# A change to a kernel

A Trainium2 kernel in Tile for eight cores. Each change is traced through the code before it is run; then its result is given, and at the end why.

## The inputs

From the reference program:

~~~python
D_MODEL = 1024
BATCH = 1
SEQ = 256
DEPTH = 2
HEAD_DIM = 64
A_HEADS = 4
MOBA_BLOCK = 256
MOBA_TOPK = 3
MOBA_Q_CHUNK = 128
B_HEADS = 8
B_KV_HEADS = 2
WINDOW = 128
C_HEADS = 4
SB_Q_BLOCK = 128
MEM_LEN = 256
X_HEADS = 4
X_HEAD_DIM = 128
D_FF = 2816
N_EXPERTS = 8
TOP_K = 2
D_FF_EXPERT = 3584
ROPE_THETA = 10000.0
EPS = 1e-6
N_BRANCH = 3
A_W = A_HEADS * HEAD_DIM
B_QW = B_HEADS * HEAD_DIM
B_KVW = B_KV_HEADS * HEAD_DIM
C_W = C_HEADS * HEAD_DIM
X_W = X_HEADS * X_HEAD_DIM
IN_W = 3 * A_W + B_QW + 2 * B_KVW + 3 * C_W + N_BRANCH * D_MODEL
N_DENSE = (DEPTH + 1) // 2
N_MOE = DEPTH // 2
kernel_name = "hybrid_moba_swa_stickbreak_gated_moe"
F32 = jnp.float32
_drawn_inputs = setup_float32
def setup_float32(seed: int = 0) -> dict:
    key = jax.random.key(0)
    ks = jax.random.split(key, 24)
    def w(k, shape, fan_in):
        return jax.random.normal(k, shape, F32) * (fan_in ** -0.5)
    def gain(k, shape):
        return 1.0 + 0.02 * jax.random.normal(k, shape, F32)
    return {
        "x": jax.random.normal(ks[0], (BATCH, SEQ, D_MODEL), F32),
        "mem": jax.random.normal(ks[1], (BATCH, MEM_LEN, D_MODEL), F32),
        "norm_mix": gain(ks[2], (DEPTH, D_MODEL)),
        "w_in": w(ks[3], (DEPTH, D_MODEL, IN_W), D_MODEL),
        "w_proj_a": w(ks[4], (DEPTH, A_W, D_MODEL), A_W),
        "w_proj_b": w(ks[5], (DEPTH, B_QW, D_MODEL), B_QW),
        "w_proj_c": w(ks[6], (DEPTH, C_W, D_MODEL), C_W),
        "w_mix_out": w(ks[7], (DEPTH, D_MODEL, D_MODEL), D_MODEL),
        "sinks": 0.5 * jax.random.normal(ks[8], (DEPTH, B_HEADS), F32),
        "norm_cross": gain(ks[9], (DEPTH, D_MODEL)),
        "norm_mem": gain(ks[10], (DEPTH, D_MODEL)),
        "w_xq": w(ks[11], (DEPTH, D_MODEL, X_W), D_MODEL),
        "w_xkv": w(ks[12], (DEPTH, D_MODEL, 2 * X_W), D_MODEL),
        "w_xo": w(ks[13], (DEPTH, X_W, D_MODEL), X_W),
        "norm_ffn": gain(ks[14], (DEPTH, D_MODEL)),
        "ffn_gate": w(ks[15], (N_DENSE, D_MODEL, D_FF), D_MODEL),
        "ffn_up": w(ks[16], (N_DENSE, D_MODEL, D_FF), D_MODEL),
        "ffn_down": w(ks[17], (N_DENSE, D_FF, D_MODEL), D_FF),
        "moe_router": w(ks[18], (N_MOE, D_MODEL, N_EXPERTS), D_MODEL),
        "moe_gate": w(ks[19], (N_MOE, N_EXPERTS, D_MODEL, D_FF_EXPERT), D_MODEL),
        "moe_up": w(ks[20], (N_MOE, N_EXPERTS, D_MODEL, D_FF_EXPERT), D_MODEL),
        "moe_down": w(ks[21], (N_MOE, N_EXPERTS, D_FF_EXPERT, D_MODEL), D_FF_EXPERT),
        "final_norm": gain(ks[22], (D_MODEL,)),
    }
def setup_float32(seed=0):
    import zlib
    import numpy as np
    out = dict(_drawn_inputs(seed))
    spreads = {}
    factors = {'sinks': 4.112,
     'norm_cross': 4.447,
     'norm_mem': 2.782,
     'final_norm': 7.996,
     'norm_ffn': 2.719}
    for name, (base, spread) in spreads.items():
        noise = np.random.default_rng([zlib.crc32(name.encode()), seed]).standard_normal(out[name].shape)
        drawn = base * np.exp(spread * noise) if base else spread * noise
        out[name] = jnp.asarray(drawn.astype(out[name].dtype))
    for name, factor in factors.items():
        out[name] = (out[name] * factor).astype(out[name].dtype)
    return out
def setup_inputs():
    return {k: jnp.asarray(v).astype(jnp.bfloat16) for k, v in setup_float32(0).items()}
~~~

## The kernel

This version passes the check below. Parts that the changes do not touch are left out, as marked.

~~~python
import numpy as np
import concourse.bass as bass
from concourse import mybir
BF = mybir.dt.bfloat16
F32 = mybir.dt.float32
F16 = mybir.dt.float16
ACT = mybir.ActivationFunctionType
OP = mybir.AluOpType
AX = mybir.AxisListType
GROUPS = [list(range(8))]
EPS = 1e-6
NEG = -1e30
def input_shard_spec():
    c8 = ("core_a", "core_b", "hbm")
    return {
        "x": (None, c8, None),
        "ffn_gate": (None, None, c8),
        "ffn_up": (None, None, c8),
        "ffn_down": (None, c8, None),
        "moe_gate": (None, c8, None, None),
        "moe_up": (None, c8, None, None),
        "moe_down": (None, c8, None, None),
    }
# ... lines 24 to 51 left out
def kernel(tc, ins, outs):
# ... lines 53 to 63 left out
    V, S, G, PE, SP = nc.vector, nc.scalar, nc.gpsimd, nc.tensor, nc.sync
    sp_pid = nc.sync.partition_id()
# ... lines 66 to 74 left out
    with ExitStack() as es:
# ... lines 76 to 79 left out
        banks = list(range(8))
        turn = [0]
        def ps(name="ps", bank=None):
            if bank is None:
                bank = banks[turn[0] % len(banks)]
                turn[0] += 1
            return pp.tile([128, 512], F32, name=name, tag="b%d" % bank)
        def wt_(shape, name, offset):
            return wp.tile(shape, BF, name=name, tag=name, offset=offset)
        loads = []
        def wdma(out, in_):
            i = SP.dma_start(out=out, in_=in_)
            if len(loads) >= 3:
                tc.add_manual_dep(i.ins, loads[-3].ins.name, mybir.DependencyInfo(mybir.DependencyClass.Sync, mybir.DependencyReason.DATA), reason="bounded queue")
            loads.append(i)
        def job(f, *a):
            f(*a)
        x_tok = ap.tile([32, 1024], BF, name="x_tok", tag="mm")
        SP.dma_start(out=x_tok[:], in_=ins["x"][0])
        ip = cp.tile([128, 256], F16, name="ip")
        SP.dma_start(out=ip[:], in_=d_ip[:])
        I16, PERM = ip[:, 0:128], ip[:, 128:256]
        A = nc.scalar
        grow = cp.tile([72, 128], BF, name="grow")
# ... lines 104 to 106 left out
        W = {}
        def alloc_layer(l):
            W["qkv", l] = wt_([128, 8, 9, 64], "wqkv%d" % l, 0)
            W["gate", l] = wt_([128, 8, 384], "wgate%d" % l, 9216)
            W["proj", l] = wt_([128, 8, 1024], "wproj%d" % l, 16384)
            W["mix", l] = wt_([128, 8, 1024], "wmix%d" % l, 32768)
            W["xq", l] = wt_([128, 8, 512], "wxq%d" % l, 49152)
            W["wo", l] = wt_([128, 4, 1024], "wo%d" % l, 57344)
            W["xkv", l] = wt_([128, 8, 2, 128], "wxkv%d" % l, 65536)
        def q_qkv(l, order):
            w = ins["w_in"][l].rearrange("(k p) n -> p k n", p=128)
            offs = [0 + sp_h2 * 64, 256 + sp_h2 * 64, 768 + sp_pid * 64, 1280 + sp_h4 * 64,
                    1536 + sp_h2 * 64, 1792 + sp_h2 * 64, 512 + sp_h2 * 64, 1408 + sp_h4 * 64,
                    2048 + sp_h2 * 64]
            for j in order:
                job(lambda j=j: wdma(W["qkv", l][:, :, j, :], w[:, :, bass.ds(offs[j], 64)]))
        def q_gate(l):
            w = ins["w_in"][l].rearrange("(k p) n -> p k n", p=128)
            for h in range(4):
                job(lambda h=h: wdma(W["gate", l][:, 2 * h:2 * h + 2], w[:, 2 * h:2 * h + 2, bass.ds(2304 + sp_pid * 384, 384)]))
        def q_rows(key, l, src, k0, kn, step):
            v = src.rearrange("(k p) n -> p k n", p=128)
            for k in range(0, kn, step):
                job(lambda k=k: wdma(W[key, l][:, k0 + k:k0 + k + step], v[:, k:k + step, :]))
        def q_proj(l):
            q_rows("proj", l, ins["w_proj_b"][l], 2, 4, 1)
            q_rows("proj", l, ins["w_proj_a"][l], 0, 2, 1)
            q_rows("proj", l, ins["w_proj_c"][l], 6, 2, 1)
        def q_mix(l):
            q_rows("mix", l, ins["w_mix_out"][l], 0, 8, 1)
        def q_xq(l):
            q_rows("xq", l, ins["w_xq"][l], 0, 8, 2)
        def q_wo(l):
            q_rows("wo", l, ins["w_xo"][l], 0, 4, 1)
        def q_xkv(l):
            src = ins["w_xkv"][l].rearrange("(k p) n -> p k n", p=128)
            for i in range(2):
                job(lambda i=i: wdma(W["xkv", l][:, :, i, :], src[:, :, bass.ds(512 * i + sp_h2 * 128, 128)]))
        alloc_layer(0)
        rp = cp.tile([128, 2, 256], F32, name="rp")
        mk = cp.tile([128, 512], BF, name="mk")
        mbt = [cp.tile([128, 386], BF, name="mb%d" % l) for l in range(2)]
        mem_tok = ap.tile([128, 2, 1024], BF, name="mem_tok", tag="rec")
        q_qkv(0, (2, 3, 4, 5, 0, 1, 6, 7, 8))
        A.dma_start(out=rp[:], in_=d_rope[:].rearrange("p (a n) -> p a n", a=2))
        for l in range(2):
            A.dma_start(out=mbt[l][:], in_=d_mb[:])
            for c in (128, 385):
                A.dma_start(out=mbt[l][:, c:c + 1], in_=ins["sinks"][l:l + 1, bass.ds(a_pid, 1)].broadcast_to((128, 1)))
        SP.dma_start(out=mk[:], in_=d_mask[bass.ds(sp_half, 1)].rearrange("a p n -> (a p) n"))
        q_gate(0)
        wdma(mem_tok[:], ins["mem"][0].rearrange("(m p) d -> p m d", p=128))
        q_proj(0)
        q_mix(0)
        q_xq(0)
        q_xkv(0)
        q_wo(0)
        wfg = wt_([128, 8, 2, 352], "wfg", 69632)
        wfd = wt_([128, 3, 1024], "wfd", 80896)
        for i, nm in enumerate(("ffn_gate", "ffn_up")):
            for h in range(2):
                job(lambda i=i, nm=nm, h=h: wdma(wfg[:, 4 * h:4 * h + 4, i, :], ins[nm][0].rearrange("(k p) n -> p k n", p=128)[:, 4 * h:4 * h + 4]))
        job(lambda: wdma(wfd[:, 0:2, :], ins["ffn_down"][0, 0:256, :].rearrange("(k p) n -> p k n", p=128)))
        job(lambda: wdma(wfd[0:96, 2, :], ins["ffn_down"][0, 256:352, :]))
        wr = cp.tile([128, 8, 8], BF, name="wr")
        job(lambda: wdma(wr[:], ins["moe_router"][0].rearrange("(k p) n -> p k n", p=128)))
        spots = [87040 + 8192 * i for i in range(5)] + [69632, 77824] + [8192 * i for i in range(8)]
        mw = {}
        def moe_alloc(i):
            c, w = i // 3, i % 3
            mw[i] = wt_([128, 4, 1024] if w == 2 else [128, 8, 512], "mw%d" % i, spots[i % 15])
        def q_moe(i):
            c, w = i // 3, i % 3
            cs = slice(c * 512, (c + 1) * 512)
            if w == 2:
                src = ins["moe_down"][0, 0, cs, :].rearrange("(k p) n -> p k n", p=128)
                for h in range(4):
                    job(lambda h=h: wdma(mw[i][:, h:h + 1], src[:, h:h + 1]))
            else:
                src = ins[("moe_gate", "moe_up")[w]][0, 0, :, cs].rearrange("(k p) n -> p k n", p=128)
                for h in range(4):
                    job(lambda h=h: wdma(mw[i][:, 2 * h:2 * h + 2], src[:, 2 * h:2 * h + 2]))
        tri = cp.tile([32, 32], F16, name="tri")
        SP.dma_start(out=tri[:], in_=d_moe[:, 0:32])
        shift = cp.tile([32, 224], F16, name="shift")
        SP.dma_start(out=shift[:], in_=d_moe[:, 32:256])
        iota = cp.tile([128, 256], F32, name="iota")
        G.iota(iota[:], pattern=[[1, 256]], base=0, channel_multiplier=0, allow_small_or_imprecise_dtypes=True)
        islot = cp.tile([128, 2], F32, name="islot")
        G.iota(islot[:], pattern=[[128, 2]], base=0, channel_multiplier=1, allow_small_or_imprecise_dtypes=True)
        ones = cp.tile([128, 128], BF, name="ones")
        V.memset(ones[:], 1.0)
        ones32 = cp.tile([128, 128], F32, name="ones32")
        V.memset(ones32[:], 1.0)
        ones16 = cp.tile([128, 128], F16, name="ones16")
        V.memset(ones16[:], 1.0)
        pw = cp.tile([128, 32], F32, name="pw")
        G.memset(pw[:], -0.5)
        obuf = cp.tile([128, 8, 2, 32], F16, name="obuf")
        G.memset(obuf[:], 0.0)
        cbuf = cp.tile([128, 8, 32], F16, name="cbuf")
# ... lines 208 to 210 left out
        gn = cp.tile([128, 9, 8], F32, name="gn")
        V.tensor_copy(gn[:].rearrange("p a b -> p (a b)"), pgn[:, 0:72])
        gains = {nm: gn[:, 2 * i:2 * i + 2, :] for i, nm in enumerate(("norm_mix", "norm_cross", "norm_mem", "norm_ffn"))}
        gfin = gn[:, 8, :]
        def exchange(dst, src, **pat):
            with tc.collective(replica_groups=GROUPS, shared_outs=[dst], sems=1) as cc:
                (r,) = cc.sems
                inc = cc.remote_dma_broadcast_einops(dst, src, remote_sem=r, **pat)
                cc.wait_inc(r, inc, acquire=[dst])
        def exchange2(d1, s1, p1, d2, s2, p2):
            with tc.collective(replica_groups=GROUPS, shared_outs=[d1, d2], sems=2) as cc:
                r1, r2 = cc.sems
                i1 = cc.remote_dma_broadcast_einops(d1, s1, remote_sem=r1, **p1)
                i2 = cc.remote_dma_broadcast_einops(d2, s2, remote_sem=r2, **p2)
                cc.wait_inc(r1, i1, acquire=[d1])
                cc.wait_inc(r2, i2, acquire=[d2])
        GATHER = dict(repeat="R p f -> S p R f")
        A2A = dict(rearrange="R p S f -> S p R f")
        def allgather(dst, src):
            exchange(dst, src, repeat="R p f -> S p R f")
        def alltoall(dst, src):
            exchange(dst, src, rearrange="R p S f -> S p R f")
        def square(xt, tag):
            sq = ap.tile([128, 8, 32], BF, name="sq" + tag, tag="sq")
            S.activation(sq[:], xt, ACT.Square)
            return sq
        def rstd_from(sq, tag, mul=1.0):
            p = ps()
            for k in range(8):
                PE.matmul(p[0:32, 0:1], sq[:, k, :], ones[:, 0:1], start=(k == 0), stop=(k == 7))
            v = ap.tile([32, 1], F32, name="v" + tag, tag="v")
            V.tensor_scalar(v[:], p[0:32, 0:1], mul / 1024, mul * EPS, OP.mult, OP.add)
            r = ap.tile([32, 1], F32, name="r" + tag, tag="r")
            G.tensor_tensor(r[:], v[:], pw[0:32, 0:1], OP.pow)
            def finish():
                dg = ap.tile([32, 32], F32, name="rd" + tag, tag="rd")
                V.tensor_scalar(dg[:], I16[0:32, 0:32], r[:], None, OP.mult)
                p2 = ps()
                PE.matmul(p2[:, 0:32], ones32[0:32, :], dg[:], start=True, stop=True)
                return p2[:, 0:32]
            return r, finish
        def norm(xt, g, out, tag):
            sq = square(xt, tag)
            xg = ap.tile([128, 8, 32], F32, name="xg" + tag, tag="xg")
            V.tensor_tensor(xg[:], xt, g.unsqueeze(2).to_broadcast([128, 8, 32]), OP.mult)
            r = rstd_from(sq, tag)[1]()
            V.tensor_tensor(out, xg[:], r.unsqueeze(1).to_broadcast([128, 8, 32]), OP.mult)
        def warm(src, n):
            p = ps("warm")
            for _ in range(n):
                PE.matmul(p[:, 0:256], I16, src, start=True, stop=True)
        def repack(h4, tag):
            hp = ap.tile([128, 8, 256], F16, name="hp" + tag, tag="hp")
            for m in range(2):
                i = V.tensor_copy(hp[:, :, m * 128:(m + 1) * 128].rearrange("p k (r t) -> p k r t", t=32),
                              h4[:, 4 * m:4 * m + 4].rearrange("p r k t -> p k r t"))
            return hp, i
        def transpose_in(tok, tag):
            p = ps()
            for k in range(8):
                PE.matmul(p[:, k * 32:(k + 1) * 32], tok[:, k * 128:(k + 1) * 128], I16[0:32, 0:32], start=True, stop=True)
            t = cp.tile([128, 8, 32], F32, name="xT" + tag, tag="xres", bufs=2)
            V.tensor_copy(t[:].rearrange("p k t -> p (k t)"), p[:, 0:256])
            return t
        def flat(t):
            return t[:].rearrange("p a b -> p (a b)")
        es.enter_context(tc.manual_schedule(engines={mybir.EngineType.PE, mybir.EngineType.Activation, mybir.EngineType.DVE}))
        x0 = transpose_in(x_tok, "x")
        h = ap.tile([128, 8, 32], F16, name="h", tag="h")
        norm(x0[:], gains["norm_mix"][:, 0, :], h[:], "m0")
        hall = ap.tile([128, 8, 8, 32], F16, name="hall", tag="hall")
        allgather(hall[:].rearrange("p r k t -> p r (k t)"), flat(h))
        warm(flat(h), 13)
        mem = {}
        kv = {}
        def mem_prep():
            mT = cp.tile([128, 8, 256], BF, name="mT")
# ... lines 288 to 293 left out
            msq = ap.tile([128, 8, 256], BF, name="msq", tag="send")
# ... lines 295 to 299 left out
            rv = ap.tile([128, 2], F32, name="rvm", tag="rvm")
            V.tensor_scalar(rv[:], pms[:, 0:2], 1.0 / 1024, EPS, OP.mult, OP.add)
            rmem = cp.tile([128, 258], F32, name="rmem")
            G.tensor_tensor(rmem[:, 256:258], rv[:], pw[:, 0:2], OP.pow)
            rdg = ap.tile([128, 2, 128], F32, name="rdg", tag="th")
# ... lines 305 to 310 left out
        def mem_split(l):
            mT = mem["T"]
            mhi = ap.tile([128, 8, 256], BF, name="mhi%d" % l, tag="mhi")
            mlo = ap.tile([128, 8, 256], BF, name="mlo%d" % l, tag="mlo")
            for k in range(8):
                g = gains["norm_mem"][:, l, k:k + 1]
                S.activation(mhi[:, k], mT[:, k], ACT.Copy, scale=g)
                V.scalar_tensor_tensor(mlo[:, k], mT[:, k], g, mhi[:, k], OP.mult, OP.subtract)
            mem["hi"], mem["lo"] = mhi, mlo
        def mem_mm(l):
            wkv = W["xkv", l]
            rmem = mem["r"]
            mhi, mlo = mem["hi"], mem["lo"]
            p = ps()
            for i, z in enumerate((mhi, mlo)):
                for k in range(8):
                    PE.matmul(p[:, 0:256], wkv[:, k, 0, :], z[:, k, :], start=(i == 0 and k == 0), stop=(i == 1 and k == 7))
            kx = cp.tile([128, 256], F32, name="kx%d" % l)
            V.tensor_tensor(kx[:], p[:, 0:256], rmem[:, 0:256], OP.mult)
            mem["kx"] = kx
        def mem_vx(l):
            wkv = W["xkv", l]
            rmem = mem["r"]
            kx, mhi, mlo = mem["kx"], mem["hi"], mem["lo"]
            vx = cp.tile([128, 2, 128], F16, name="vx%d" % l)
            p2 = ps()
            for m in range(2):
                for i, z in enumerate((mhi, mlo)):
                    for k in range(8):
                        PE.matmul(p2[:, m * 128:(m + 1) * 128], z[:, k, m * 128:(m + 1) * 128], wkv[:, k, 1, :], start=(i == 0 and k == 0), stop=(i == 1 and k == 7))
                S.activation(vx[:, m, :], p2[:, m * 128:(m + 1) * 128], ACT.Copy, scale=rmem[:, 256 + m:257 + m])
            return kx, vx
        def split_gain(xt, g, tag):
            xg = ap.tile([128, 8, 32], F32, name="xs" + tag, tag="xg")
            V.tensor_tensor(xg[:], xt[:], g.unsqueeze(2).to_broadcast([128, 8, 32]), OP.mult)
            hi = ap.tile([128, 8, 32], BF, name="xhi" + tag, tag="xhi")
            S.copy(hi[:], xg[:])
            lo = ap.tile([128, 8, 32], BF, name="xlo" + tag, tag="xlo")
            V.tensor_tensor(lo[:], xg[:], hi[:], OP.subtract)
            return xg, hi, lo
        dm = cp.tile([128, 1], F32, name="dm")
        def dummy(f, src):
            S.activation(dm[0:src.shape[0]], src, f)
        def softmax_T(p, lo, hi, keytiles, tag, bank, scale=1.0):
            n = hi - lo
            nm = ap.tile([128, 1], F32, name="nm" + tag, tag="nm" + tag)
            V.tensor_reduce(nm[:], p[:, lo:hi], AX.X, OP.max, negate=True)
            e = ap.tile([128, n], F16, name="e" + tag, tag="e" + tag)
            sm = ap.tile([128, 1], F32, name="sm" + tag, tag="sm" + tag)
            S.activation(e[:], p[:, lo:hi], ACT.Exp, bias=nm[:], scale=1.0, accum_out=sm[:])
            rv = ap.tile([128, 1], F32, name="rv" + tag, tag="rv" + tag)
            V.reciprocal(rv[:], sm[:])
            dg = ap.tile([128, 128], F16, name="dg" + tag, tag="dg" + tag)
            V.tensor_scalar(dg[:], I16, rv[:], None, OP.mult)
            for i in range(keytiles):
                PE.matmul(bank[:, i * 128:(i + 1) * 128], e[:, i * 128:(i + 1) * 128], dg[:], start=True, stop=True)
        def mixer(l, hall, xt):
            wqkv, wgate = W["qkv", l], W["gate", l]
            def hT(k):
                return hall[:, :, k, :]
            def qk(j, name):
                p = ps(name)
                for k in range(8):
                    PE.matmul(p[:, 0:256], wqkv[:, k, j:j + 2, :], hT(k), start=(k == 0), stop=(k == 7))
                return p
            qA = ap.tile([64, 128], F16, name="qA", tag="qA")
            kA = ap.tile([64, 256], F16, name="kA", tag="kA")
            qB = ap.tile([64, 256], F16, name="qB", tag="qB")
            kB = ap.tile([64, 256], F16, name="kB", tag="kB")
            qC = ap.tile([64, 128], F16, name="qC", tag="qC")
            kC = ap.tile([64, 256], F16, name="kC", tag="kC")
            vv = ap.tile([128, 2, 192], F16, name="vv", tag="vv")
            gsend = ap.tile([128, 8, 3, 32], F16, name="gsend", tag="gsend")
            pT = ap.tile([128, 7, 128], F16, name="pT", tag="pT")
            sc = ap.tile([128, 257], F32, name="sc", tag="sc")
            tgs = {}
            def gate_mm(j):
                p = ps("pg")
                for k in range(8):
                    PE.matmul(p[:, 0:256], wgate[:, k, j * 128:(j + 1) * 128], hT(k), start=(k == 0), stop=(k == 7))
                tgs[j] = p
            def gate_act(j):
                p = tgs[j]
                tgs[j] = ap.tile([128, 256], F32, name="tg", tag="tg", bufs=2)
                S.activation(tgs[j][:], p[:, 0:256], ACT.Tanh, scale=0.5)
            def gate_out(j):
                V.tensor_scalar(gsend[:, :, j, :], tgs[j][:].rearrange("p (s t) -> p s t", t=32), 0.5, 0.5, OP.mult, OP.add)
            def rope_cs(p, tag):
                cs = ap.tile([128, 2, 256], F16, name="cs" + tag, tag="cs" + tag)
                V.tensor_tensor(cs[:, 0, :], p[:, 0:256], rp[:, 0, :], OP.mult)
                V.tensor_tensor(cs[:, 1, :], p[:, 0:256], rp[:, 1, :], OP.mult)
                return cs
            def rope_mm(cs, tag):
                p2 = ps("rope" + tag)
                PE.matmul(p2[:, 0:256], I16, cs[:, 0, :], start=True, stop=False)
                PE.matmul(p2[:, 0:256], PERM, cs[:, 1, :], start=False, stop=True)
                return p2
            LB, LA, LC = ps("LB", 5), ps("LA", 6), ps("LC", 7)
# ... lines 409 to 423 left out
            th = ap.tile([128, 256], F32, name="th", tag="th")
# ... lines 425 to 429 left out
            def v_mm(m):
                for k in range(8):
                    PE.matmul(pv[:, m * 192:(m + 1) * 192], hp[:, k, m * 128:(m + 1) * 128], wqkv[:, k, 6:9, :], start=(k == 0), stop=(k == 7))
            v_mm(0)
            kp = ap.tile([128, 256], F32, name="kp", tag="kp")
# ... lines 435 to 442 left out
            def sm_max(t):
                L, lo, hi = parts[t]
                nm[t] = ap.tile([128, 1], F32, name="nm" + t, tag="nm" + t)
                V.tensor_reduce(nm[t][:], L[:, lo:hi], AX.X, OP.max, negate=True)
            def sm_exp(t):
                L, lo, hi = parts[t]
                e[t] = ap.tile([128, hi - lo], F16, name="e" + t, tag="e" + t)
                sm[t] = ap.tile([128, 1], F32, name="sm" + t, tag="sm" + t)
                S.activation(e[t][:], L[:, lo:hi], ACT.Exp, bias=nm[t][:], scale=1.0, accum_out=sm[t][:])
            def sm_diag(t):
                rv = ap.tile([128, 1], F32, name="rv" + t, tag="rv" + t)
                V.reciprocal(rv[:], sm[t][:])
                dg[t] = ap.tile([128, 128], F16, name="dg" + t, tag="dg" + t)
                V.tensor_scalar(dg[t][:], I16, rv[:], None, OP.mult)
# ... lines 457 to 470 left out
            wC = ap.tile([128, 256], F16, name="wC", tag="wC")
# ... lines 472 to 500 left out
            orec = ap.tile([128, 8, 2, 32], F16, name="orec", tag="orec")
            banks[:] = [5, 6, 7, 0, 1, 2, 3, 4]
            turn[0] = 0
            grec = ap.tile([128, 24, 32], F16, name="grec", tag="grec")
            exchange2(orec[:].rearrange("p r j t -> p r (j t)"), obuf[:].rearrange("p r j t -> p r (j t)"), A2A,
                      grec[:].rearrange("p (r j) t -> p r (j t)", r=8), gsend[:].rearrange("p s j t -> p s (j t)"), A2A)
            ac = ap.tile([128, 2, 2, 32], F16, name="ac", tag="ac")
            bt = ap.tile([128, 4, 32], F16, name="bt", tag="bt")
# ... lines 509 to 519 left out
            mm = [ap.tile([128, 256], F16, name="mm%d" % i, tag="mm%d" % i) for i in range(4)]
            m16 = ap.tile([128, 8, 32], F16, name="m16", tag="m16")
# ... lines 522 to 537 left out
            xn = cp.tile([128, 8, 32], F32, name="xm%d" % l, tag="xres", bufs=2)
            V.tensor_tensor(flat(xn), flat(xt), pm[:, 0:256], OP.add)
            return xn
        def cross(l, xt):
# ... lines 542 to 546 left out
            for i, z in enumerate((hi, lo)):
                for j in range(4):
                    for k in range(8):
                        PE.matmul(p[:, j * 32:(j + 1) * 32], wq[:, k, j * 128:(j + 1) * 128], z[:, k, :], start=(i == j == k == 0), stop=(i == 1 and k == 7), skip_group_check=True)
                if i == 0:
                    r = finish()
            rb = ap.tile([128, 32], F32, name="rb", tag="rb")
            V.tensor_copy(rb[:], r)
            qs = ap.tile([128, 4, 2, 32], F32, name="qs", tag="qs")
            V.tensor_tensor(qs[:], p[:, 0:128].rearrange("p (h t) -> p h t", h=4).unsqueeze(2).to_broadcast([128, 4, 2, 32]),
                            rb[:].unsqueeze(1).unsqueeze(1).to_broadcast([128, 4, 2, 32]), OP.mult)
            qr = ap.tile([128, 8, 32], F32, name="qr", tag="qr")
            alltoall(qr[:], qs[:].rearrange("p h r t -> p (h r) t"))
            if l == 0:
                mem_mm(0)
                kv[0] = mem_vx(0)
            kx, vx = kv[l]
            qx = ap.tile([128, 128], F32, name="qx", tag="qx")
            i = V.tensor_copy(qx[:].rearrange("p (r t) -> p r t", t=32), qr[:, bass.ds(v_half * 4, 4), :])
            hook("qr", l, i)
            L = ps("Lx")
            PE.matmul(L[:, 0:256], qx[:], kx[:], start=True, stop=True)
            t = ps("tx")
            softmax_T(L, 0, 256, 2, "x", t[:, 0:256])
            if l == 0:
                dummy(ACT.Silu, t[:, 0:1])
            pxT = ap.tile([128, 2, 128], F16, name="pxT", tag="pxT")
            V.tensor_copy(pxT[:].rearrange("p a b -> p (a b)"), t[:, 0:256])
            po = ps("pox")
            for i in range(2):
                PE.matmul(po[:, 0:128], vx[:, i, :], pxT[:, i, :], start=(i == 0), stop=(i == 1))
            V.tensor_copy(cbuf[:, bass.ds(v_half * 4, 4), :], po[:, 0:128].rearrange("p (s t) -> p s t", t=32))
            crec = ap.tile([128, 8, 32], F16, name="crec", tag="crec")
            alltoall(crec[:], cbuf[:])
            co = ap.tile([128, 4, 32], F16, name="co", tag="co")
            c2 = crec[:].rearrange("p (h r) t -> p h r t", r=2)
            i = V.tensor_tensor(co[:], c2[:, :, 0, :], c2[:, :, 1, :], OP.add)
            hook("crec", l, i)
            wo = W["wo", l]
            pm = ps("pwo")
            for j in range(8):
                for k in range(4):
                    PE.matmul(pm[:, j * 32:(j + 1) * 32], wo[:, k, j * 128:(j + 1) * 128], co[:, k, :], start=(k == 0), stop=(k == 3))
            xn = cp.tile([128, 8, 32], F32, name="xc%d" % l, tag="xres", bufs=2)
            V.tensor_tensor(flat(xn), flat(xt), pm[:, 0:256], OP.add)
            return xn
        def reduce_add(send, xt, name):
            rec = ap.tile([128, 8, 256], F16, name="rec", tag="rec")
            alltoall(rec[:], send[:].rearrange("p s j t -> p s (j t)"))
            if name == "xf0":
                mem_split(1)
                mem_mm(1)
            p = ps("pr")
            for r in range(8):
                PE.matmul(p[:, 0:256], I16, rec[:, r, :], start=(r == 0), stop=(r == 7))
            xn = cp.tile([128, 8, 32], F32, name=name, tag="xres", bufs=2)
            i = V.tensor_tensor(flat(xn), flat(xt), p[:, 0:256], OP.add)
            hook("rec", name, i)
            return xn
        def ffn(xt):
            hf = ap.tile([128, 8, 32], F16, name="hf", tag="h")
            norm(xt[:], gains["norm_ffn"][:, 0, :], hf[:], "f0")
            fa = ap.tile([128, 8, 8, 32], F16, name="fa", tag="hall")
            allgather(fa[:].rearrange("p r k t -> p r (k t)"), flat(hf))
            warm(flat(hf), 13)
            hid = ap.tile([128, 3, 256], F16, name="hid", tag="mm")
            for f in range(3):
                n = 128 if f < 2 else 96
                p = ps("pf")
                for u in range(2):
                    for k in range(8):
# ... lines 618 to 620 left out
                sl = ap.tile([128, 256], F32, name="sl", tag="tg", bufs=2)
                S.activation(sl[0:n], p[0:n, 0:256], ACT.Silu)
                V.tensor_tensor(hid[0:n, f, :], sl[0:n], p[0:n, 256:512], OP.mult)
            dummy(ACT.Exp, hid[0:96, 2, 0:1])
            send = ap.tile([128, 8, 8, 32], F16, name="send", tag="send")
            for jj in range(4):
                p = ps("pd")
                for i in range(2):
                    j = jj * 2 + i
                    for f in range(3):
                        n = 128 if f < 2 else 96
                        PE.matmul(p[:, i * 256:(i + 1) * 256], wfd[0:n, f, j * 128:(j + 1) * 128], hid[0:n, f, :], start=(f == 0), stop=(f == 2))
                dst = send[:, :, jj * 2:jj * 2 + 2, :].rearrange("p s j t -> p j s t")
                src = p[:, 0:512].rearrange("p (j s t) -> p j s t", j=2, t=32)
                if jj % 2 == 0:
                    V.tensor_copy(dst, src)
                else:
                    S.copy(dst, src)
            return reduce_add(send, xt, "xf0")
        def moe(xt):
            pf = [ps("pf%d" % i, bank=i) for i in range(3)]
            for t in pf:
                V.memset(t[:], 0.0)
            banks[:] = [3, 4, 5, 6, 7]
            sq = square(xt[:], "f1")
            xg, hi, lo = split_gain(xt, gains["norm_ffn"][:, 1, :], "f1")
            rt2, finish = rstd_from(sq, "f1")
            pr = ps("prt")
            for i, z in enumerate((hi, lo)):
                for k in range(8):
                    PE.matmul(pr[0:32, 0:8], z[:, k, :], wr[:, k, :], start=(i == 0 and k == 0), stop=(i == 1 and k == 7))
            r = finish()
            hf = ap.tile([128, 8, 32], F16, name="hfm", tag="h")
            V.tensor_tensor(hf[:], xg[:], r.unsqueeze(1).to_broadcast([128, 8, 32]), OP.mult)
            fa = ap.tile([128, 8, 8, 32], F16, name="fam", tag="hall")
            lg = ap.tile([32, 8], F32, name="lg", tag="lg")
            V.tensor_copy(lg[:], pr[0:32, 0:8])
            mx = ap.tile([32, 8], F32, name="mx", tag="mx")
            V.max(mx[:], lg[:])
            df = ap.tile([32, 1], F32, name="df", tag="df")
            V.tensor_scalar(df[:], mx[:, 0:1], mx[:, 1:2], rt2[:], OP.subtract, OP.mult)
            th = ap.tile([32, 1], F32, name="th2", tag="th2")
            S.activation(th[:], df[:], ACT.Tanh, scale=0.5)
            is1 = ap.tile([32, 8], F32, name="is1", tag="is1")
            V.tensor_scalar(is1[:], lg[:], mx[:, 0:1], -0.5, OP.is_ge, OP.add)
            V.tensor_scalar(is1[:], is1[:], th[:], 0.5, OP.mult, OP.add)
            wt = ap.tile([32, 8], F32, name="wt", tag="wt")
            V.scalar_tensor_tensor(wt[:], lg[:], mx[:, 1:2], is1[:], OP.is_ge, OP.mult)
            wrec = ap.tile([32, 8], F32, name="wrec", tag="wrec")
            dummy(ACT.Silu, th[:])
            exchange2(fa[:].rearrange("p r k t -> p r (k t)"), flat(hf), GATHER, wrec[:].unsqueeze(2), wt[:].unsqueeze(2), A2A)
            warm(flat(hf), 13)
            hp, i = repack(fa, "f1")
            hook("fam", 1, i)
            htok = ap.tile([128, 2, 1024], BF, name="htok", tag="mhi")
            for m in range(2):
                for q in range(2):
                    p = ps("ptk")
                    for k in range(4):
                        PE.matmul(p[:, k * 128:(k + 1) * 128], hp[:, 4 * q + k, m * 128:(m + 1) * 128], I16, start=True, stop=True)
                    dst = htok[:, m, q * 512:(q + 1) * 512]
                    if q:
                        S.copy(dst, p[:])
                    else:
                        V.tensor_copy(dst, p[:])
            acc = [ps("acc%d" % i, bank=4 + i) for i in range(4)]
            banks[:] = [3]
            sel = ap.tile([32, 8], F32, name="sel", tag="sel")
            V.tensor_scalar(sel[:], wrec[:], 0.0, None, OP.is_gt)
            cum = ap.tile([32, 8], F32, name="cum", tag="cum")
            V.tensor_tensor_scan(cum[:], sel[:], sel[:], 0.0, OP.add, OP.bypass)
            tot = ap.tile([32, 1], F16, name="tot", tag="tot")
# ... lines 693 to 696 left out
            nt = ap.tile([1, 1], mybir.dt.int32, name="nt", tag="nt")
            V.tensor_scalar(nt[:], pc[0:1, 4:5], 1.0, None, OP.max)
            off = ap.tile([32, 8], F32, name="off", tag="off")
            V.scalar_tensor_tensor(off[:], sel[:], -999.0, cum[:], OP.mult, OP.add)
            pos = ap.tile([32, 8], F16, name="pos", tag="pos")
# ... lines 702 to 704 left out
            n = PE.value_load(nt[0:1, 0:1], min_val=1, max_val=256)
            sreg = PE.shape_register(0)
            PE.move_shape([sreg], [((1, n),)])
            psl = ap.tile([128, 2], F32, name="psl", tag="psl")
            V.tensor_copy(psl[:], pc[:, 8:10])
            P = ap.tile([128, 2, 256], BF, name="P", tag="th")
            for m in range(2):
                V.tensor_scalar(P[:, m, :], iota[:], psl[:, m:m + 1], None, OP.is_equal)
            X = ap.tile([128, 8, 256], BF, name="X", tag="mlo")
            for q in range(4):
                for i in range(2):
                    k = 2 * q + i
                    for m in range(2):
                        PE.matmul(acc[q][:, i * 256:(i + 1) * 256], htok[:, m, k * 128:(k + 1) * 128], P[:, m, :], start=(m == 0), stop=(m == 1))
                dst = X[:, 2 * q:2 * q + 2, :].rearrange("p a b -> p (a b)")
                if q % 2:
                    S.copy(dst, acc[q][:])
                else:
                    V.tensor_copy(dst, acc[q][:])
            def sh(a):
                return a.shape_from_register(sreg)
            def spread(v, name):
                d = ap.tile([32, 8, 32], F16, name="d" + name, tag="dgw")
                V.tensor_tensor(d[:], I16[0:32, 0:32].unsqueeze(1).to_broadcast([32, 8, 32]), v[:].unsqueeze(2).to_broadcast([32, 8, 32]), OP.mult)
                p = ps("p" + name)
                PE.matmul(p[:, 0:256], ones16[0:32, :], d[:], start=True, stop=True)
                t = ap.tile([128, 256], F32, name=name, tag={"wb": "qs", "pb": "qr"}[name])
                S.copy(t[:], p[:, 0:256])
                return t
            PT = ap.tile([128, 2, 256], F16, name="PT", tag="pT")
            hids = {}
            def up(c, f):
                if f == 0:
                    hids[c] = ap.tile([128, 4, 256], BF, name="hidm", tag="hidm", bufs=2)
                p = pf[(4 * c + f) % 3]
                for ui in range(2):
                    for k in range(8):
                        PE.matmul(sh(p[:, ui * 256:(ui + 1) * 256]), mw[3 * c + ui][:, k, f * 128:(f + 1) * 128], sh(X[:, k, :]), start=(k == 0), stop=(k == 7))
                sl = ap.tile([128, 256], F32, name="sl", tag="tg", bufs=2)
                S.activation(sl[:], p[:, 0:256], ACT.Silu)
                V.tensor_tensor(hids[c][:, f, :], sl[:], p[:, 256:512], OP.mult)
            def down(c, f):
                for j in range(8):
                    PE.matmul(sh(acc[j // 2][:, (j % 2) * 256:(j % 2) * 256 + 256]), mw[3 * c + 2][:, f, j * 128:(j + 1) * 128], sh(hids[c][:, f, :]),
                              start=(c == 0 and f == 0 and j % 2 == 0), stop=(c == 6 and f == 3), skip_group_check=True)
            for F in range(30):
                if F < 28:
# ... lines 752 to 759 left out
                    pb = spread(pos, "pb")
                    for q in range(2):
                        V.scalar_tensor_tensor(PT[:, q, :], pb[:], islot[:, q:q + 1], wb[:], OP.is_equal, OP.mult)
                if F >= 2:
                    down((F - 2) // 4, (F - 2) % 4)
                    if F % 4 == 1 and F // 4 * 3 - 1 + 15 < 21:
                        moe_alloc(F // 4 * 3 - 1 + 15)
                        q_moe(F // 4 * 3 - 1 + 15)
            y = ap.tile([128, 8, 256], F16, name="y", tag="hp")
            for q in range(4):
                dst = y[:, 2 * q:2 * q + 2, :].rearrange("p a b -> p (a b)")
                if q % 2:
                    S.copy(dst, acc[q][:])
                else:
                    V.tensor_copy(dst, acc[q][:])
            banks[:] = list(range(8))
            yt = ap.tile([128, 2, 1024], F16, name="yt", tag="mhi")
            for q in range(2):
                for m in range(2):
                    p = ps("pyt")
                    for k in range(4):
                        PE.matmul(p[:, k * 128:(k + 1) * 128], y[:, 4 * q + k, m * 128:(m + 1) * 128], I16, start=True, stop=True)
                    dst = yt[:, m, q * 512:(q + 1) * 512]
                    if m:
                        S.copy(dst, p[:])
                    else:
                        V.tensor_copy(dst, p[:])
            send = ap.tile([128, 8, 8, 32], F16, name="sendm", tag="send")
            for jj in range(4):
# ... lines 789 to 797 left out
                else:
                    V.tensor_copy(dst, src)
            return reduce_add(send, xt, "xf1")
        def moes(*ids):
            for i in ids:
                moe_alloc(i)
                q_moe(i)
        def hook(name, l, inst):
            pass
# ... lines 807 to 810 left out
        q_xkv(1)
        q_qkv(1, (2, 3, 4, 5, 0, 1, 6, 7, 8))
        q_gate(1)
        q_proj(1)
        q_mix(1)
        q_xq(1)
        q_wo(1)
# ... lines 818 to 820 left out
        h1 = ap.tile([128, 8, 32], F16, name="h1", tag="h")
        norm(xt[:], gains["norm_mix"][:, 1, :], h1[:], "m1")
        hall1 = ap.tile([128, 8, 8, 32], F16, name="hall1", tag="hall")
        allgather(hall1[:].rearrange("p r k t -> p r (k t)"), flat(h1))
        kv[1] = mem_vx(1)
        xt = mixer(1, hall1, xt)
        moes(7, 8, 9, 10, 11, 12)
# ... lines 828 to 830 left out
        yf = ap.tile([128, 8, 32], F16, name="yf", tag="zm")
# ... lines 832 to 836 left out
        ob = ap.tile([128, 256], BF, name="ob", tag="h")
        V.tensor_copy(ob[:], p[:, 0:256])
        oall = ap.tile([128, 8, 256], BF, name="oall", tag="rec")
        allgather(oall[:], ob[:])
        for j in range(4):
            SP.dma_start(out=outs[0][0].rearrange("(r t) (j d) -> j t r d", r=8, j=4)[j], in_=oall[32 * j:32 * j + 32])
~~~

## The check

Each version is built for the chip and then run in the instruction-level simulator with its race detector on. The run must end, and the outputs must be finite and agree with the reference within bounds. A version can fail by a data race, a semaphore race, a deadlock, NaN or inf, wrong values, a read of memory that it has not written, or a refusal by the build. The simulator fills memory that was never written with NaN and refuses most reads of bytes that still belong to an earlier tile. Tile gives a tile its slot at its first write; tiles of one tag take their slots in the order in which the code first writes them, while other ready work may be reordered; a deadlock over slots is found when the kernel is built.

## Change 1, to the kernel above

~~~diff
--- before.py
+++ after.py
@@ -122,22 +122,32 @@
                 job(lambda j=j: wdma(W["qkv", l][:, :, j, :], w[:, :, bass.ds(offs[j], 64)]))
         def q_gate(l):
             w = ins["w_in"][l].rearrange("(k p) n -> p k n", p=128)
-            for h in range(4):
-                job(lambda h=h: wdma(W["gate", l][:, 2 * h:2 * h + 2], w[:, 2 * h:2 * h + 2, bass.ds(2304 + sp_pid * 384, 384)]))
+            for h in range(2):
+                job(lambda h=h: wdma(W["gate", l][:, 4 * h:4 * h + 4], w[:, 4 * h:4 * h + 4, bass.ds(2304 + sp_pid * 384, 384)]))
+        COLS = (slice(0, 384), slice(384, 768), slice(768, 1024))
         def q_rows(key, l, src, k0, kn, step):
             v = src.rearrange("(k p) n -> p k n", p=128)
             for k in range(0, kn, step):
-                job(lambda k=k: wdma(W[key, l][:, k0 + k:k0 + k + step], v[:, k:k + step, :]))
-        def q_proj(l):
-            q_rows("proj", l, ins["w_proj_b"][l], 2, 4, 1)
+                wdma(W[key, l][:, k0 + k:k0 + k + step, :], v[:, k:k + step, :])
+        def q_cols(tile_, src, k0, kn):
+            v = src.rearrange("(k p) n -> p k n", p=128)
+            for c in COLS:
+                wdma(tile_[:, k0:k0 + kn, c], v[:, 0:kn, c])
+        def q_proja(l):
             q_rows("proj", l, ins["w_proj_a"][l], 0, 2, 1)
+        def q_projcb(l):
             q_rows("proj", l, ins["w_proj_c"][l], 6, 2, 1)
+            q_cols(W["proj", l], ins["w_proj_b"][l], 2, 4)
         def q_mix(l):
-            q_rows("mix", l, ins["w_mix_out"][l], 0, 8, 1)
+            for h in range(2):
+                q_cols(W["mix", l], ins["w_mix_out"][l][512 * h:512 * h + 512], 4 * h, 4)
+        def q_k332(tile_, v):
+            for k, n in ((0, 3), (3, 3), (6, 2)):
+                wdma(tile_[:, k:k + n], v[:, k:k + n])
         def q_xq(l):
-            q_rows("xq", l, ins["w_xq"][l], 0, 8, 2)
+            q_k332(W["xq", l], ins["w_xq"][l].rearrange("(k p) n -> p k n", p=128))
         def q_wo(l):
-            q_rows("wo", l, ins["w_xo"][l], 0, 4, 1)
+            q_cols(W["wo", l], ins["w_xo"][l], 0, 4)
         def q_xkv(l):
             src = ins["w_xkv"][l].rearrange("(k p) n -> p k n", p=128)
             for i in range(2):
@@ -147,6 +157,7 @@
         mk = cp.tile([128, 512], BF, name="mk")
         mbt = [cp.tile([128, 386], BF, name="mb%d" % l) for l in range(2)]
         mem_tok = ap.tile([128, 2, 1024], BF, name="mem_tok", tag="rec")
+        q_proja(0)
         q_qkv(0, (2, 3, 4, 5, 0, 1, 6, 7, 8))
         A.dma_start(out=rp[:], in_=d_rope[:].rearrange("p (a n) -> p a n", a=2))
         for l in range(2):
@@ -156,7 +167,7 @@
         SP.dma_start(out=mk[:], in_=d_mask[bass.ds(sp_half, 1)].rearrange("a p n -> (a p) n"))
         q_gate(0)
         wdma(mem_tok[:], ins["mem"][0].rearrange("(m p) d -> p m d", p=128))
-        q_proj(0)
+        q_projcb(0)
         q_mix(0)
         q_xq(0)
         q_xkv(0)
@@ -180,12 +191,11 @@
             cs = slice(c * 512, (c + 1) * 512)
             if w == 2:
                 src = ins["moe_down"][0, 0, cs, :].rearrange("(k p) n -> p k n", p=128)
-                for h in range(4):
-                    job(lambda h=h: wdma(mw[i][:, h:h + 1], src[:, h:h + 1]))
+                for c in COLS:
+                    wdma(mw[i][:, :, c], src[:, :, c])
             else:
                 src = ins[("moe_gate", "moe_up")[w]][0, 0, :, cs].rearrange("(k p) n -> p k n", p=128)
-                for h in range(4):
-                    job(lambda h=h: wdma(mw[i][:, 2 * h:2 * h + 2], src[:, 2 * h:2 * h + 2]))
+                q_k332(mw[i], src)
         tri = cp.tile([32, 32], F16, name="tri")
         SP.dma_start(out=tri[:], in_=d_moe[:, 0:32])
         shift = cp.tile([32, 224], F16, name="shift")
@@ -331,7 +341,7 @@
         def mem_vx(l):
             wkv = W["xkv", l]
             rmem = mem["r"]
-            kx, mhi, mlo = mem["kx"], mem["hi"], mem["lo"]
+            mhi, mlo = mem["hi"], mem["lo"]
             vx = cp.tile([128, 2, 128], F16, name="vx%d" % l)
             p2 = ps()
             for m in range(2):
@@ -339,7 +349,7 @@
                     for k in range(8):
                         PE.matmul(p2[:, m * 128:(m + 1) * 128], z[:, k, m * 128:(m + 1) * 128], wkv[:, k, 1, :], start=(i == 0 and k == 0), stop=(i == 1 and k == 7))
                 S.activation(vx[:, m, :], p2[:, m * 128:(m + 1) * 128], ACT.Copy, scale=rmem[:, 256 + m:257 + m])
-            return kx, vx
+            return vx
         def split_gain(xt, g, tag):
             xg = ap.tile([128, 8, 32], F32, name="xs" + tag, tag="xg")
             V.tensor_tensor(xg[:], xt[:], g.unsqueeze(2).to_broadcast([128, 8, 32]), OP.mult)
@@ -364,6 +374,7 @@
             V.tensor_scalar(dg[:], I16, rv[:], None, OP.mult)
             for i in range(keytiles):
                 PE.matmul(bank[:, i * 128:(i + 1) * 128], e[:, i * 128:(i + 1) * 128], dg[:], start=True, stop=True)
+            return dg
         def mixer(l, hall, xt):
             wqkv, wgate = W["qkv", l], W["gate", l]
             def hT(k):
@@ -559,17 +570,19 @@
             alltoall(qr[:], qs[:].rearrange("p h r t -> p (h r) t"))
             if l == 0:
                 mem_mm(0)
-                kv[0] = mem_vx(0)
-            kx, vx = kv[l]
+            kx = mem["kx"]
             qx = ap.tile([128, 128], F32, name="qx", tag="qx")
             i = V.tensor_copy(qx[:].rearrange("p (r t) -> p r t", t=32), qr[:, bass.ds(v_half * 4, 4), :])
             hook("qr", l, i)
             L = ps("Lx")
             PE.matmul(L[:, 0:256], qx[:], kx[:], start=True, stop=True)
             t = ps("tx")
-            softmax_T(L, 0, 256, 2, "x", t[:, 0:256])
             if l == 0:
-                dummy(ACT.Silu, t[:, 0:1])
+                kv[0] = mem_vx(0)
+            vx = kv[l]
+            dgx = softmax_T(L, 0, 256, 2, "x", t[:, 0:256])
+            if l == 0:
+                dummy(ACT.Silu, dgx[:, 0:1])
             pxT = ap.tile([128, 2, 128], F16, name="pxT", tag="pxT")
             V.tensor_copy(pxT[:].rearrange("p a b -> p (a b)"), t[:, 0:256])
             po = ps("pox")
@@ -623,25 +636,27 @@
                 V.tensor_tensor(hid[0:n, f, :], sl[0:n], p[0:n, 256:512], OP.mult)
             dummy(ACT.Exp, hid[0:96, 2, 0:1])
             send = ap.tile([128, 8, 8, 32], F16, name="send", tag="send")
+            pd = [ps("pd") for _ in range(4)]
+            def fdown(f, js):
+                n = 128 if f < 2 else 96
+                for j in js:
+                    PE.matmul(pd[j // 2][:, (j % 2) * 256:(j % 2) * 256 + 256], wfd[0:n, f, j * 128:(j + 1) * 128], hid[0:n, f, :],
+                              start=(f == 0 and j % 2 == 0), stop=(f == 2), skip_group_check=True)
+            fdown(0, range(8))
+            fdown(1, range(8))
             for jj in range(4):
-                p = ps("pd")
-                for i in range(2):
-                    j = jj * 2 + i
-                    for f in range(3):
-                        n = 128 if f < 2 else 96
-                        PE.matmul(p[:, i * 256:(i + 1) * 256], wfd[0:n, f, j * 128:(j + 1) * 128], hid[0:n, f, :], start=(f == 0), stop=(f == 2))
+                fdown(2, (2 * jj, 2 * jj + 1))
                 dst = send[:, :, jj * 2:jj * 2 + 2, :].rearrange("p s j t -> p j s t")
-                src = p[:, 0:512].rearrange("p (j s t) -> p j s t", j=2, t=32)
+                src = pd[jj][:, 0:512].rearrange("p (j s t) -> p j s t", j=2, t=32)
                 if jj % 2 == 0:
                     V.tensor_copy(dst, src)
                 else:
                     S.copy(dst, src)
             return reduce_add(send, xt, "xf0")
         def moe(xt):
-            pf = [ps("pf%d" % i, bank=i) for i in range(3)]
-            for t in pf:
-                V.memset(t[:], 0.0)
-            banks[:] = [3, 4, 5, 6, 7]
+            acc = [ps("acc%d" % i, bank=4 + i) for i in range(4)]
+            banks[:] = [0, 1, 2, 3]
+            turn[0] = 0
             sq = square(xt[:], "f1")
             xg, hi, lo = split_gain(xt, gains["norm_ffn"][:, 1, :], "f1")
             rt2, finish = rstd_from(sq, "f1")
@@ -669,6 +684,11 @@
             wrec = ap.tile([32, 8], F32, name="wrec", tag="wrec")
             dummy(ACT.Silu, th[:])
             exchange2(fa[:].rearrange("p r k t -> p r (k t)"), flat(hf), GATHER, wrec[:].unsqueeze(2), wt[:].unsqueeze(2), A2A)
+            for i in range(4):
+                if i % 2:
+                    S.activation(acc[i][:], rp[:].rearrange("p a n -> p (a n)"), ACT.Copy, scale=0.0)
+                else:
+                    V.memset(acc[i][:], 0.0)
             warm(flat(hf), 13)
             hp, i = repack(fa, "f1")
             hook("fam", 1, i)
@@ -678,12 +698,7 @@
                     p = ps("ptk")
                     for k in range(4):
                         PE.matmul(p[:, k * 128:(k + 1) * 128], hp[:, 4 * q + k, m * 128:(m + 1) * 128], I16, start=True, stop=True)
-                    dst = htok[:, m, q * 512:(q + 1) * 512]
-                    if q:
-                        S.copy(dst, p[:])
-                    else:
-                        V.tensor_copy(dst, p[:])
-            acc = [ps("acc%d" % i, bank=4 + i) for i in range(4)]
+                    S.copy(htok[:, m, q * 512:(q + 1) * 512], p[:])
             banks[:] = [3]
             sel = ap.tile([32, 8], F32, name="sel", tag="sel")
             V.tensor_scalar(sel[:], wrec[:], 0.0, None, OP.is_gt)
@@ -710,19 +725,21 @@
             P = ap.tile([128, 2, 256], BF, name="P", tag="th")
             for m in range(2):
                 V.tensor_scalar(P[:, m, :], iota[:], psl[:, m:m + 1], None, OP.is_equal)
+            def sh(a):
+                return a.shape_from_register(sreg)
             X = ap.tile([128, 8, 256], BF, name="X", tag="mlo")
             for q in range(4):
                 for i in range(2):
                     k = 2 * q + i
                     for m in range(2):
-                        PE.matmul(acc[q][:, i * 256:(i + 1) * 256], htok[:, m, k * 128:(k + 1) * 128], P[:, m, :], start=(m == 0), stop=(m == 1))
+                        PE.matmul(sh(acc[q][:, i * 256:(i + 1) * 256]), htok[:, m, k * 128:(k + 1) * 128], sh(P[:, m, :]),
+                                  start=(i == m == 0), stop=(i == m == 1), skip_group_check=True)
                 dst = X[:, 2 * q:2 * q + 2, :].rearrange("p a b -> p (a b)")
                 if q % 2:
                     S.copy(dst, acc[q][:])
                 else:
                     V.tensor_copy(dst, acc[q][:])
-            def sh(a):
-                return a.shape_from_register(sreg)
+            pf = [ps("pf%d" % i, bank=i) for i in range(3)]
             def spread(v, name):
                 d = ap.tile([32, 8, 32], F16, name="d" + name, tag="dgw")
                 V.tensor_tensor(d[:], I16[0:32, 0:32].unsqueeze(1).to_broadcast([32, 8, 32]), v[:].unsqueeze(2).to_broadcast([32, 8, 32]), OP.mult)
@@ -743,8 +760,8 @@
                 sl = ap.tile([128, 256], F32, name="sl", tag="tg", bufs=2)
                 S.activation(sl[:], p[:, 0:256], ACT.Silu)
                 V.tensor_tensor(hids[c][:, f, :], sl[:], p[:, 256:512], OP.mult)
-            def down(c, f):
-                for j in range(8):
+            def down(c, f, js=range(8)):
+                for j in js:
                     PE.matmul(sh(acc[j // 2][:, (j % 2) * 256:(j % 2) * 256 + 256]), mw[3 * c + 2][:, f, j * 128:(j + 1) * 128], sh(hids[c][:, f, :]),
                               start=(c == 0 and f == 0 and j % 2 == 0), stop=(c == 6 and f == 3), skip_group_check=True)
             for F in range(30):
@@ -760,13 +777,15 @@
                     pb = spread(pos, "pb")
                     for q in range(2):
                         V.scalar_tensor_tensor(PT[:, q, :], pb[:], islot[:, q:q + 1], wb[:], OP.is_equal, OP.mult)
-                if F >= 2:
+                if 2 <= F < 26:
                     down((F - 2) // 4, (F - 2) % 4)
                     if F % 4 == 1 and F // 4 * 3 - 1 + 15 < 21:
                         moe_alloc(F // 4 * 3 - 1 + 15)
                         q_moe(F // 4 * 3 - 1 + 15)
             y = ap.tile([128, 8, 256], F16, name="y", tag="hp")
             for q in range(4):
+                for f in range(4):
+                    down(6, f, (2 * q, 2 * q + 1))
                 dst = y[:, 2 * q:2 * q + 2, :].rearrange("p a b -> p (a b)")
                 if q % 2:
                     S.copy(dst, acc[q][:])
@@ -811,7 +830,8 @@
         q_xkv(1)
         q_qkv(1, (2, 3, 4, 5, 0, 1, 6, 7, 8))
         q_gate(1)
-        q_proj(1)
+        q_proja(1)
+        q_projcb(1)
         q_mix(1)
         q_xq(1)
         q_wo(1)
@@ -839,4 +859,4 @@
         oall = ap.tile([128, 8, 256], BF, name="oall", tag="rec")
         allgather(oall[:], ob[:])
         for j in range(4):
-            SP.dma_start(out=outs[0][0].rearrange("(r t) (j d) -> j t r d", r=8, j=4)[j], in_=oall[32 * j:32 * j + 32])
+            (SP, nc.scalar)[j % 2].dma_start(out=outs[0][0].rearrange("(r t) (j d) -> j t r d", r=8, j=4)[j], in_=oall[32 * j:32 * j + 32])
~~~

### Trace

1. Inventory, in diff order.
   - Weight loaders: q_gate 2×4 k-rows. COLS is 384/384/256. q_rows has no job. q_proj is split into q_proja and q_projcb. q_mix, q_wo and proj_b go by columns, q_xq by 3/3/2. Buffers are the wp weight tiles and the `loads` chain.
   - q_moe: down tiles by COLS, gate/up by q_k332.
   - mem_vx returns only vx; kx comes from mem["kx"]. softmax_T returns dg; the dummy reads dgx.
   - ffn: four open pd banks, f-major loop.
   - moe: acc (b4..b7) named first, banks [0,1,2,3], turn 0. The pf memsets are removed and acc zeroing is added after exchange2. htok copies all go to ScalarE.
   - X matmuls use sh(). pf (b0..b2) is created after X.
   - down gets js; chunk 6 moves into the y loop.
   - Output DMAs alternate between SP and ACT.

2. Are all weight bytes loaded under the new slicing?
   - Gate: h=0 gives k 0..3, h=1 gives 4..7.
   - Proj: a writes k 0,1; c writes 6,7; b writes 2..5 over columns 0:384, 384:768, 768:1024, which is all 1024.
   - Mix: rows 512h..512h+511 are four k-tiles into `4 * h`. Wo: k 0..3 by three column groups.
   - q_k332: (0,3),(3,3),(6,2) covers 8, used for [128,8,512] tiles.
   - moe_down: [128,4,1024] over COLS.
   - `q_proja(0)` comes after `alloc_layer(0)`, so its tile exists. In layer 1 the qkv and gate loads stay ahead of it. Each load waits on the one three earlier, always an already issued load, so the chain has no cycle.

3. Does cross(1) see the right kx? In layer 0 `mem_mm(0)` sets mem["kx"] just before `kx = mem["kx"]`. Later `mem_mm(1)` runs inside reduce_add for "xf0", after cross(0), so cross(1) gets kx1. `kv[1] = mem_vx(1)` now holds vx alone, and `vx = kv[l]` matches. These names agree.

4. Can the moved mem_vx block the scheduled engines?
   - PE order: L matmul, vx matmuls, then the softmax transposes waiting on dg.
   - ScalarE: vx copies wait on PE, then Exp waits on the VectorE max. VectorE: max waits on L, reciprocal waits on Exp.
   - Every wait points backward. `dummy(ACT.Silu, dgx[:, 0:1])` reads an F16 SBUF tile written by VectorE, which is legal for ScalarE.

5. ffn: do four open groups clobber each other?
   - Each pd tile has its own bank out of eight rotating ones.
   - Trip j=0, f=0 has start true and clears the bank's bits; j=1, f=0 has start false, finds its columns clear and overwrites.
   - f=1 and f=2 then add. f=2 uses n=96 rows of wfd and hid, both written for 0:96.
   - The Trainium skill's PSUM page names this idiom: only the first matmul in the bank has first_mm, with disjoint columns. `fdown(2, ...)` for jj+1 writes another bank than the copy of pd[jj].

6. acc in moe.
   - acc[0], acc[2] are set by `V.memset(acc[i][:], 0.0)`; acc[1], acc[3] by a ScalarE Copy of rp with scale 0.0, rp being 2×256 = 512 finite F32 columns. All 512 columns of each bank are therefore written by acc itself.
   - X matmuls: (i,m)=(0,0) start; (0,1) adds; (1,0) overwrites cleared columns; (1,1) adds and stops. With a run-time n only columns 0..n-1 and 256..256+n-1 are written.
   - The full read `acc[q][:]` meets zeros elsewhere. down's first matmul starts the bank again, and the zeros past n remain for y. No unwritten byte here.

7. Last chunk of down: F=2..25 covers (0,0) to (5,3). The y loop runs f=0..3 for j=2q, 2q+1, so chunk 6 covers all eight j. hids[6] is written by up through F=27; hids has two buffers, for c=5 and 6. The refill test at F=5 gives 17, F=9 gives 20, F=13 gives 23 and is refused, so both refills survive the `F < 26` limit.

8. pf: who writes the columns that up reads?
   - up writes `sh(p[:, ui * 256:(ui + 1) * 256])`, that is n columns in each half.
   - It then reads `S.activation(sl[:], p[:, 0:256], ACT.Silu)` and `p[:, 256:512]` in full.
   - In the earlier version `V.memset(t[:], 0.0)` on the three pf tiles wrote columns n..255 and 256+n..511. That block is gone, and no printed replacement names pf.

9. Can n be 256 on every core, making the gap empty? `n = PE.value_load(nt[0:1, 0:1], min_val=1, max_val=256)` is the token count of this core's expert. TOP_K = 2 over 256 tokens gives 512 assignments across eight experts, on average 64. At most two cores can have 256, so on at least six cores the gap exists; at n=64 it is columns 64..255 and 320..511.

10. What lies in the gap?
    - With turn 0 and four banks: the rstd p takes b0, prt b1, finish b2, warm b3, and the four ptk tiles b0, b1, b2, b3.
    - Each ptk writes 4×128 = 512 columns. banks then becomes [3], so spread and the other default-bank work keep to b3.
    - pf[0..2] follow the ptk tiles in b0..b2. The first up matmul gives pf[0] its slot. Its start flag, as the Trainium skill's PSUM page says, clears bits and not data.
    - So columns n..255 of pf[0] hold finite ptk values, written under an earlier tile. NaN is not what is met.

11. Would those stale values alter the output? Silu of them lands in hids columns past n, but down reads `sh(hids[c][:, f, :])`, only n columns. So the numbers would stay right on the chip. The check, however, refuses a read of bytes that still belong to an earlier tile, and `p[:, 0:256]` makes one at the first `up`. The left-out lines at the head of the F loop are not seen; printed code creates pf just before spread and writes it only in up.

12. Output DMAs: ScalarE queue DMAs are HWDGE like SP ones, each j covers a separate d range, and each reads oall after the gather's acquire. Order between the two queues does not matter.

13. Weighing: loaders, kx/vx, pd groups, acc zeroing and chunk 6 all close. The pf gap stays open, arises on most cores on every schedule, and comes at the first Silu of the expert loop. The forecast is a refused read of another tile's leftover PSUM data. The remaining doubt is whether a run-time-shaped write is credited with its full static extent.

Verdict before the run: it reads memory that it has not written, or goes out of bounds (chance of passing: 21 in 100).

### Result

The version read memory that it had not written, or went out of bounds.

~~~text
concourse.bass_interp.WorkerFailure: Worker process crashed during simulation: 1 (exit code 1), 2 (exit code 1), 3 (exit code 1), 4 (exit code 1), 5 (exit code 1), 6 (exit code 1), 7 (exit code 1), 8 (exit code 1)
Worker 1 raised RuntimeError: Attempt to read data for psum tensor pf0_1927 (id: 96) accessed memory that's potentially conflicting with
- ptk_1846 (line 86, id: 91)
(The other workers' errors are in this exception's `raised`, and on stderr.)
~~~

## Trying a fix

Steps 8, 10 and 11 found this: `pf0_1927` is `pf[0]`, and `ptk_1846` is bank 0's earlier `ptk` tile, still owning the columns past n at the first Silu. Each of the three `pf` tiles needs a full-bank write before `up`; zeros directly after their creation supply it.

~~~diff
--- before.py
+++ after.py
@@ -741,4 +741,6 @@
                     V.tensor_copy(dst, acc[q][:])
             pf = [ps("pf%d" % i, bank=i) for i in range(3)]
+            for t in pf:
+                V.memset(t[:], 0.0)
             def spread(v, name):
                 d = ap.tile([32, 8, 32], F16, name="d" + name, tag="dgw")
~~~

The three memsets claim banks 0 to 2 after the `ptk` tiles have been copied out, and write all 512 columns of each before `up` reads both halves. The matmuls then overwrite n columns per half, leaving zeros beyond. No slot cycle appears, since every earlier user is already ordered ahead on PE and ScalarE. The remaining risk is a later fault that the crash hid, in chunk 6 or the output DMAs, whose printed code closes. Chance of passing: 87 in 100.

The patched version passed the check.

The pass confirms that three full-bank writes close the refused read; it was not run on a chip. The patch gives every column that `up` reads a write under `pf` itself, and adds no order beyond the writes. It only quiets the check: by the code the outputs do not depend on those columns, so on a chip they are the same with and without it. It gives up the removal of three `pf` memsets: the first `up` on each bank now waits for one, and VectorE carries them after the X copies. The forecast's "every earlier user is already ordered ahead on PE and ScalarE" is false: VectorE read the rstd, prt and finish tiles, earlier in its own order.

## Why change 1 failed

The deciding rule is the check's stated refusal of a read of bytes that still belong to an earlier tile. Before the change, the memsets at the head of `moe` wrote all 512 columns under `pf` itself, and `banks[:] = [3, 4, 5, 6, 7]` kept later default tiles off those banks.

On a chip the stale values are finite and reach only hids columns past n, which `sh(hids[c][:, f, :])` never reads. By the code only the checker objects.

The trace in hindsight. The forecast of the failing version was right. Steps 8, 10 and 11 decided it and hold. The result settles step 13's doubt: a run-time-shaped write is not credited with its full static extent. The refill values 17, 20 and 23 of step 7 and the gap at n=64 of step 9 recount correctly. Step 9's meaning of n and step 7's span of `up` rest partly on left-out lines; that all eight workers failed fits n below 256 on each. The patched version's pass bears out step 13's view that the loaders, kx and vx, the pd groups, the acc zeroing and chunk 6 close.

To carry over. When a change removes the clearing of PSUM tiles that are written through a run-time shape but read at full width, check which earlier tile last held those banks and who writes the columns past the run-time count.
